# A change to a kernel

A Trainium2 kernel in Tile for eight cores. Each change is traced through the code before it is run; then its result is given, and at the end why.

## The inputs

From the reference program:

~~~python
D_MODEL = 2048
BATCH = 1
SEQ = 256
DEPTH = 1
CHUNK = 64
Q_BLOCK = 128
MIX_WIDTH = D_MODEL
MLA_HEADS = 8
MLA_Q_RANK = 512
MLA_KV_RANK = 256
MLA_NOPE_DIM = 128
MLA_ROPE_DIM = 64
MLA_V_DIM = 128
FOX_HEADS = 8
FOX_HEAD_DIM = 128
D_FF = 5632
MACARON_WEIGHT = 0.5
ROPE_THETA = 10000.0
EPS = 1e-6
N_MOD = 9
FOX_WIDTH = FOX_HEADS * FOX_HEAD_DIM
IN_SIZES = (MLA_Q_RANK, MLA_KV_RANK, MLA_ROPE_DIM, FOX_WIDTH, FOX_WIDTH, FOX_WIDTH, FOX_HEADS)
IN_WIDTH = sum(IN_SIZES)
IN_OFFSETS = tuple(int(v) for v in np.cumsum(IN_SIZES)[:-1])
kernel_name = "hybrid_mla_fox_macaron_adaln_block"
_drawn_inputs = setup_float32
def setup_float32(seed: int = 0) -> dict:
    key = jax.random.key(0)
    ks = jax.random.split(key, 32)
    f32 = jnp.float32
    L, D = DEPTH, D_MODEL
    def w(k, shape, fan_in, mult=1.0):
        return jax.random.normal(k, shape, f32) * (mult * fan_in ** -0.5)
    def gain(k, dim):
        return 1.0 + 0.05 * jax.random.normal(k, (L, dim), f32)
    return {
        "x": jax.random.normal(ks[0], (BATCH, SEQ, D), f32),
        "c": jax.random.normal(ks[1], (BATCH, D), f32),
        "w_ada": w(ks[2], (L, D, N_MOD * D), D, 0.5),
        "b_ada": 0.02 * jax.random.normal(ks[3], (L, N_MOD * D), f32),
        "g_ffn1_pre": gain(ks[4], D),
        "g_ffn1_post": gain(ks[5], D),
        "w1_gate": w(ks[6], (L, D, D_FF), D),
        "w1_up": w(ks[7], (L, D, D_FF), D),
        "w1_down": w(ks[8], (L, D_FF, D), D_FF),
        "g_mix_pre": gain(ks[9], D),
        "g_mix_post": gain(ks[10], D),
        "w_in": w(ks[11], (L, D, IN_WIDTH), D),
        "b_forget": jax.random.uniform(ks[12], (L, FOX_HEADS), f32, 1.0, 4.0),
        "g_q_a": gain(ks[13], MLA_Q_RANK),
        "w_uq": w(ks[14], (L, MLA_Q_RANK, MLA_HEADS * (MLA_NOPE_DIM + MLA_ROPE_DIM)), MLA_Q_RANK),
        "g_kv_a": gain(ks[15], MLA_KV_RANK),
        "w_ukv": w(ks[16], (L, MLA_KV_RANK, MLA_HEADS * (MLA_NOPE_DIM + MLA_V_DIM)), MLA_KV_RANK),
        "w_o": w(ks[17], (L, MIX_WIDTH, D), MIX_WIDTH),
        "g_ffn2_pre": gain(ks[18], D),
        "g_ffn2_post": gain(ks[19], D),
        "w2_gate": w(ks[20], (L, D, D_FF), D),
        "w2_up": w(ks[21], (L, D, D_FF), D),
        "w2_down": w(ks[22], (L, D_FF, D), D_FF),
    }
def setup_float32(seed=0):
    import zlib
    import numpy as np
    out = dict(_drawn_inputs(seed))
    spreads = {}
    factors = {'g_ffn1_pre': 5.306,
     'g_ffn1_post': 6.992,
     'g_mix_pre': 3.447,
     'g_mix_post': 3.882,
     'g_q_a': 8.0,
     'g_kv_a': 6.447,
     'g_ffn2_pre': 5.647,
     'g_ffn2_post': 8.0}
    for name, (base, spread) in spreads.items():
        noise = np.random.default_rng([zlib.crc32(name.encode()), seed]).standard_normal(out[name].shape)
        drawn = base * np.exp(spread * noise) if base else spread * noise
        out[name] = __import__('jax').numpy.asarray(drawn.astype(out[name].dtype))
    for name, factor in factors.items():
        out[name] = (out[name] * factor).astype(out[name].dtype)
    return out
def setup_inputs():
    return {k: jnp.asarray(v).astype(jnp.bfloat16) for k, v in setup_float32(0).items()}
~~~

## The kernel

This version passes the check below.

~~~python
import math
import numpy as np
import ml_dtypes
import concourse.bass as bass
from concourse import mybir
F32 = mybir.dt.float32
BF = mybir.dt.bfloat16
FH = mybir.dt.float16
AF = mybir.ActivationFunctionType
OP = mybir.AluOpType
AX = mybir.AxisListType
P = 128
D = 2048
KD = 16
NF = 6
EPS = 1e-6
AHEAD = 2.35
NEG = -1e30
def input_shard_spec():
    a = ("core_a", "core_b", "hbm")
    spec = {}
    for n in ("w1_gate", "w1_up", "w2_gate", "w2_up"):
        spec[n] = (None, None, a)
    for n in ("w1_down", "w2_down"):
        spec[n] = (None, a, None)
    return spec
def _consts():
    i = np.arange(P)
    ident = np.eye(P)
    chunk = np.where((i[None, :] // 64) <= (i[:, None] // 64), 0.0, NEG)
    causal = np.where(i[None, :] <= i[:, None], 0.0, NEG)
    cb = np.concatenate([ident, chunk, causal], axis=1).astype(ml_dtypes.bfloat16)
    s = -math.sqrt(128.0)
    tri = np.where(i[:, None] <= i[None, :], s, 0.0)
    u = np.concatenate([tri, np.full((P, P), s)], axis=1)
    half = 32
    inv = (np.float32(10000.0) ** (-np.arange(half, dtype=np.float32) / np.float32(half))).astype(np.float32)
    ang = np.arange(256, dtype=np.float32)[:, None] * inv[None, :]
    cos, sin = np.cos(ang).T, np.sin(ang).T
    c64 = np.concatenate([cos, cos], 0)
    s64 = np.concatenate([-sin, sin], 0)
    t2 = np.concatenate([c64, s64], 0)
    cf = t2.astype(np.float32)
    return cb, cf
def _sel():
    e = np.zeros((104, P))
    for i in range(64):
        e[40 + i, i] = 1.0
        e[40 + (i + 32) % 64, 64 + i] = 1.0
    return e.astype(np.float16)
def kernel(tc, ins, outs):
    nc = tc.nc
    out = outs[0]
    G = [list(range(8))]
    cbn, cfn = _consts()
    cb_d = nc.inline_tensor(cbn, name="cb")
    cf_d = nc.inline_tensor(cfn, name="cf")
    import contextlib
    with contextlib.ExitStack() as st:
        sb = st.enter_context(tc.sbuf_pool(name="sb", bufs=1))
        wk = st.enter_context(tc.sbuf_pool(name="wk", bufs=2))
        wad = st.enter_context(tc.sbuf_pool(name="wad", bufs=6))
        w1p = st.enter_context(tc.sbuf_pool(name="w1p", bufs=1))
        pg = st.enter_context(tc.psum_pool(name="pg", bufs=3))
        py = st.enter_context(tc.psum_pool(name="py", bufs=2))
        ps = st.enter_context(tc.psum_pool(name="ps", bufs=3))
        def T(shape, dt, name):
            return sb.tile(shape, dt, name=name, tag=name)
        def W(shape, dt, name):
            return wk.tile(shape, dt, name=name, tag=name)
        def V(shape, dt, name):
            return w1p.tile(shape, dt, name=name, tag=name)
        nc.scalar.preload_act_table_set("natural_log_exp_and_others")
        epst = T([P, 1], F32, "epst")
        nc.vector.memset(epst[:], EPS)
        def rsqrt(o, i, scale):
            nc.scalar.activation(o, i, AF.Ln, bias=epst[:], scale=scale)
            nc.scalar.activation(o, o, AF.Exp, scale=-0.5)
        def silu_mul(o, g, u, n):
            e = W([P, P], F32, "sg")
            nc.scalar.activation(e[0:n, :], g, AF.Exp, scale=-1.0)
            nc.scalar.activation(e[0:n, :], e[0:n, :], AF.Ln, bias=1.0)
            nc.scalar.activation(e[0:n, :], e[0:n, :], AF.Exp, scale=-1.0)
            nc.vector.tensor_mul(e[0:n, :], e[0:n, :], g)
            nc.vector.tensor_mul(o, e[0:n, :], u)
        st.enter_context(tc.manual_schedule(engines={mybir.EngineType.PE, mybir.EngineType.SP, mybir.EngineType.DVE, mybir.EngineType.Activation, mybir.EngineType.Pool}))
        yrecv = [[T([P, 8, 256], FH, f"yrecv{i}{a}") for a in range(2)] for i in range(2)]
        hall = [[T([P, 8, 256], FH, f"hall{i}{a}") for a in range(2)] for i in range(2)]
        vsets = [[0, 1], [2, 4], [3], [5], [7, 6], [8]]
        modall = [T([P, 8, len(v) * 2], F32, f"modall{i}") for i, v in enumerate(vsets)]
        latall = [T([104, 8, P], FH, f"latall{a}") for a in range(2)]
        wf = T([P, 8, 16], BF, "wf")
        shared = [t[:] for l in (*yrecv, *hall) for t in l] + [t[:] for t in (*modall[:5], *latall, wf)]
        nsem = 5 + 8 + 4 + 2 + 1
        ccst = st.enter_context(contextlib.ExitStack())
        cc = ccst.enter_context(tc.collective(replica_groups=G, shared_outs=shared, sems=nsem))
        semi = iter(cc.sems)
        def gather(dst, src, pattern):
            s = next(semi)
            i = cc.remote_dma_broadcast_einops(dst, src, remote_sem=s, repeat=pattern)
            cc.wait_inc(s, i, acquire=[dst])
        heavy = []
        mmo = [None]
        gate = [None]
        gates = []
        tiny = []
        def load(dst, src):
            i = nc.sync.dma_start(out=dst, in_=src)
            n = 2 * int(np.prod(dst.shape))
            us = 0.06 + n * max(1.0, 512 / (2 * dst.shape[-1])) / 360e3
            acc = 0.0
            for j, t in reversed(heavy):
                if acc >= AHEAD:
                    tc.add_manual_dep(i.ins, j.ins.name,
                                      mybir.DependencyInfo(mybir.DependencyClass.Sync, mybir.DependencyReason.DATA), reason="window")
                    break
                acc += t
            for gi in gates:
                tc.add_manual_dep(i.ins, gi.name, mybir.DependencyInfo(mybir.DependencyClass.Sync, mybir.DependencyReason.DATA), reason="gate")
            gates.clear()
            heavy.append((i, us))
            if tiny and len(heavy) > 16:
                tiny.pop(0)()
            return i
        cb = T([P, 3 * P], BF, "cb")
        nc.scalar.dma_start(out=cb[:], in_=cb_d[:, :])
        ident = cb[:, 0:P]
        identh_t = T([P, P], FH, "identh")
        nc.vector.tensor_copy(out=identh_t[:], in_=ident)
        identh = identh_t[:]
        chunkm = cb[:, P:2 * P]
        causalm = cb[:, 2 * P:3 * P]
        onesb_t = T([P, P], BF, "onesb")
        nc.vector.memset(onesb_t[:], 1.0)
        onesb = onesb_t[:]
        o256 = T([P, P], BF, "o256")
        nc.vector.memset(o256[:], 1.0 / 256)
        o512 = T([P, P], BF, "o512")
        nc.vector.memset(o512[:], 1.0 / 512)
        onesf_t = T([P, P], F32, "onesf")
        nc.vector.memset(onesf_t[:], 1.0)
        onesf = onesf_t[:]
        par = T([112, P], BF, "par")
        names = ["g_ffn1_pre", "g_ffn1_post", "g_mix_pre", "g_mix_post", "g_ffn2_pre", "g_ffn2_post"]
        nc.scalar.dma_start(out=par[0:16, :], in_=ins["c"][0, :].rearrange("(k p) -> k p", p=P))
        glr = T([8, 104], BF, "glr")
        nc.vector.memset(glr[:], 0.0)
        bown = T([9, 2, P], BF, "bown")
        bv = ins["b_ada"][0, :].rearrange("(j x) -> j x", j=9)
        x_tok = [wk.tile([P, D], BF, name="xtok", tag="big4") for a in range(2)]
        for a in range(2):
            load(x_tok[a][:], ins["x"][0, a * P:(a + 1) * P, :])
        pid = nc.sync.partition_id()
        pidv = nc.vector.partition_id()
        for n, name in enumerate(names):
            nc.gpsimd.dma_start(out=par[16 + n * 16:32 + n * 16, :], in_=ins[name][0, :].rearrange("(k p) -> k p", p=P))
        def load_ada(j):
            tt = []
            for h in range(2):
                t = wad.tile([P, 8, 256], BF, name="wada", tag="wada")
                tt.append(t)
                for e in range(2):
                    r0 = h * 1024 + e * 512
                    src = ins["w_ada"][0, r0:r0 + 512, bass.ds(pid * 256 + j * D, 256)]
                    load(t[:, e * 4:(e + 1) * 4, :], src.rearrange("(k p) c -> p k c", p=P))
            return tt
        wa = {0: load_ada(0), 1: load_ada(1)}
        nc.sync.dma_start(out=bown[:].rearrange("j c p -> j (c p)"), in_=bv[:, bass.ds(pid * 256, 256)])
        wA = T([P, KD, 768], BF, "wA")
        wB = T([P, KD, 640], BF, "wB")
        wd = T([P, 6, D], BF, "wd")
        nc.gpsimd.memset(wd[64:128, 2, :], 0.0)
        hT = [T([P, 6, P], FH, f"hT{a}") for a in range(2)]
        for a in range(2):
            nc.gpsimd.memset(hT[a][64:128, 2, :], 0.0)
        def load_gu(pre, nm, c0, n, t, off, kp):
            src = ins[f"{pre}_{nm}"][0, :, c0:c0 + n].rearrange("(k p) c -> p k c", p=P)
            for k in range(0, KD, kp):
                load(t[:, k:k + kp, off:off + n], src[:, k:k + kp, :])
                yield
        def load_d(pre, g):
            c = slice(g * 512, (g + 1) * 512)
            src = ins[f"{pre}_down"]
            load(wd[:, 0:2, c], src[0, 0:256, c].rearrange("(f p) c -> p f c", p=P))
            load(wd[0:64, 2, c], src[0, 256:320, c])
            load(wd[:, 3:5, c], src[0, 320:576, c].rearrange("(f p) c -> p f c", p=P))
            load(wd[:, 5, c], src[0, 576:704, c])
        def load_ffn(pre, ada=()):
            for _ in ffn_loads(pre, ada):
                pass
        def ffn_loads(pre, ada=()):
            for pt in (("gate", 0, 320, wA, 0, 4), ("up", 0, 256, wB, 0, 4), ("up", 256, 448, wA, 320, 2), ("gate", 320, 384, wB, 256, 2)):
                yield from load_gu(pre, *pt)
            for g in range(4):
                load_d(pre, g)
                yield
            for j in ada:
                wa[j] = load_ada(j)
                yield
        xo = T([32, D], BF, "xo")
        for a in range(2):
            nc.sync.dma_start(out=xo[a * 16:(a + 1) * 16, :], in_=ins["x"][0, bass.ds(pid * 16 + a * P, 16), :])
        wfo = T([P, 2, 8], BF, "wfo")
        bf_ = T([1, 2], BF, "bf_")
        gq, gkv = ins["g_q_a"], ins["g_kv_a"]
        cf = T([P, 2 * P], F32, "cf")
        sel = T([104, P], FH, "sel")
        sel_d = nc.inline_tensor(_sel(), name="seld")
        wfv = ins["w_in"][0, bass.ds(pid * 256, 256), 3904:3912].rearrange("(k p) c -> p k c", p=P)
        for d_, s_ in ((wfo[:], wfv), (bf_[0:1, 0:1], ins["b_forget"][0:1, bass.ds(pid, 1)]),
                       (glr[0:4, :], gq[0, 0:416].rearrange("(s p) -> s p", p=104)), (glr[4:5, 0:96], gq[0:1, 416:512]),
                       (glr[4:5, 96:104], gkv[0:1, 0:8]), (glr[5:7, :], gkv[0, 8:216].rearrange("(s p) -> s p", p=104)),
                       (glr[7:8, 0:40], gkv[0:1, 216:256]), (cf[:], cf_d[:, :]), (sel[:], sel_d[:, :])):
            tiny.append(lambda d_=d_, s_=s_: nc.sync.dma_start(out=d_, in_=s_))
        pT_ps = ps.tile([P, 112], BF, name="pT_ps", tag="ps")
        nc.tensor.transpose(pT_ps[:, 0:16], par[0:16, :], ident[0:16, 0:16])
        cond = T([P, 16], FH, "cond")
        ce = T([P, 16], F32, "ce")
        nc.scalar.activation(ce[:], pT_ps[:, 0:16], AF.Exp, scale=-1.0)
        nc.vector.tensor_scalar(out=ce[:], in0=ce[:], scalar1=1.0, scalar2=None, op0=OP.add)
        nc.vector.reciprocal(out=ce[:], in_=ce[:])
        nc.vector.tensor_mul(cond[:], ce[:], pT_ps[:, 0:16])
        pT2 = ps.tile([P, 112], BF, name="pT2", tag="ps")
        nc.tensor.transpose(pT2[:, :], par[:, :], ident[0:112, 0:112])
        gains = T([P, 6, 16], F32, "gains")
        nc.vector.tensor_copy(out=gains[:].rearrange("p a b -> p (a b)"), in_=pT2[:, 16:112])
        badaT = T([P, 9, 2], F32, "badaT")
        def load_bias():
            bT = ps.tile([P, 2, 10], BF, name="bT", tag="ps")
            for c in range(2):
                nc.tensor.transpose(bT[:, c, 0:9], bown[:, c, :], ident[0:9, 0:9])
            nc.vector.tensor_copy(out=badaT[:].rearrange("p j c -> p c j"), in_=bT[:, :, 0:9])
        rope2 = cf[:, :]
        modown = {}
        def modvec(j):
            i = [i for i, v in enumerate(vsets) if j in v][0]
            if i not in modown:
                modown[i] = W([P, 2 * len(vsets[i])], F32, f"modown{i}")
            n = vsets[i].index(j)
            pm = ps.tile([P, 2], F32, name="pm", tag="ps")
            for c in range(2):
                for k in range(KD):
                    mmo[0] = nc.tensor.matmul(pm[:, c:c + 1], lhsT=wa[j][k // 8][:, k % 8, c * P:(c + 1) * P],
                                     rhs=cond[:, k:k + 1], start=(k == 0), stop=(k == KD - 1))
            if j == 0:
                load_bias()
            nc.vector.tensor_add(modown[i][:, 2 * n:2 * n + 2], pm[:], badaT[:, j, :])
        def modsend(i):
            gather(modall[i][:], modown[i][:], "R p f -> S p R f")
        def mods(i):
            for j in vsets[i]:
                modvec(j)
            modsend(i)
        def mvec(j):
            for i, vs in enumerate(vsets):
                if j in vs:
                    n = vs.index(j)
                    return modall[i][:, :, 2 * n:2 * n + 2]
        def gain(i):
            return gains[:, i, :].rearrange("p (r c) -> p r c", c=2)
        def make_B(j_sc, gi, name):
            t = T([P, 8, 2], F32, name)
            nc.vector.scalar_tensor_tensor(out=t[:], in0=mvec(j_sc), scalar=1.0, in1=gain(gi), op0=OP.add, op1=OP.mult)
            return t[:].rearrange("p r c -> p (r c)")
        def make_A(j, gi, wgt, name):
            t = T([P, 8, 2], F32, name)
            nc.vector.scalar_tensor_tensor(out=t[:], in0=mvec(j), scalar=float(wgt), in1=gain(gi), op0=OP.mult, op1=OP.mult)
            return t[:].rearrange("p r c -> p (r c)")
        def make_S(j, name):
            t = T([P, 8, 2], F32, name)
            nc.vector.tensor_copy(out=t[:], in_=mvec(j))
            return t[:].rearrange("p r c -> p (r c)")
        xnT = [T([P, KD, P], FH, f"xnT{a}") for a in range(2)]
        h1 = xnT
        dgs = []
        for a in range(2):
            ss = W([P, 1], F32, "ss")
            junk = xnT[a][:].rearrange("p k t -> p (k t)").bitcast(BF)
            nc.scalar.activation(junk, x_tok[a][:], AF.Square, accum_out=ss[:])
            rs = W([P, 1], F32, "rs")
            rsqrt(rs[:], ss[:], 1.0 / D)
            dg = W([P, P], FH, "dg")
            nc.vector.tensor_scalar(out=dg[:], in0=ident, scalar1=rs[:], scalar2=None, op0=OP.mult)
            dgs.append(dg)
        def xprep(a, g):
            tp = py.tile([P, 4, P], F32, name="tp", tag="yp")
            for kk in range(4):
                k = g * 4 + kk
                nc.tensor.matmul(tp[:, kk, :], lhsT=x_tok[a][:, k * P:(k + 1) * P], rhs=dgs[a][:], start=True, stop=True)
            if g % 2 == 0:
                nc.scalar.copy(out=xnT[a][:, g * 4:(g + 1) * 4, :], in_=tp[:])
            else:
                nc.vector.tensor_copy(out=xnT[a][:, g * 4:(g + 1) * 4, :], in_=tp[:])
        xT = [T([P, KD, 16], F32, f"xT{a}") for a in range(2)]
        xx = [T([P, 16], F32, f"xx{a}") for a in range(2)]
        def own_x():
            tpo = ps.tile([P, KD, 32], BF, name="tpo", tag="ps")
            for k in range(KD):
                nc.tensor.transpose(tpo[:, k, :], xo[:, k * P:(k + 1) * P], ident[0:32, 0:32])
            for a in range(2):
                nc.vector.tensor_copy(out=xT[a][:], in_=tpo[:, :, a * 16:(a + 1) * 16])
        def colsums(sq, n):
            pst = ps.tile([P, n, 16], F32, name="pst", tag="ps")
            for k in range(KD):
                mmo[0] = nc.tensor.matmul(pst[:], lhsT=onesb, rhs=sq[:, :, k, :], start=(k == 0), stop=(k == KD - 1))
            return pst
        def own_xx():
            for a in range(2):
                sq = w1p.tile([P, 1, KD, 16], BF, name="xsq", tag="s3")
                nc.scalar.activation(sq[:, 0, :, :], xT[a][:], AF.Square)
                pst = colsums(sq[:], 1)
                nc.vector.tensor_copy(out=xx[a][:], in_=pst[:, 0, :])
        def warm(n):
            t = py.tile([P, 4, P], F32, name="warm", tag="yp")
            for _ in range(n):
                nc.tensor.matmul(t[:].rearrange("p a b -> p (a b)"), lhsT=ident, rhs=x_tok[0][:, 0:512], start=True, stop=True)
        for g in range(4):
            xprep(0, g)
        modvec(0)
        xprep(1, 0)
        xprep(1, 1)
        modvec(1)
        modsend(0)
        xprep(1, 2)
        xprep(1, 3)
        own_x()
        own_xx()
        B1 = make_B(1, 0, "B1")
        S1 = make_S(0, "S1")
        for a in range(2):
            for k in range(KD):
                if k % 4 == 2:
                    nc.scalar.activation(h1[a][:, k, :], xnT[a][:, k, :], AF.Identity, bias=S1[:, k:k + 1], scale=B1[:, k:k + 1])
                else:
                    (nc.gpsimd if k % 4 == 3 else nc.vector).tensor_scalar(
                        out=h1[a][:, k, :], in0=xnT[a][:, k, :], scalar1=B1[:, k:k + 1], scalar2=S1[:, k:k + 1], op0=OP.mult, op1=OP.add)
        def gate_up(f, hk, a):
            t = pg.tile([P, 2, P], F32, name="gu", tag="gu")
            gu_mm(f, hk, t, 0)
            gu_mm(f, hk, t, 1)
            gu_act(f, a, t)
        def gate_up_split(f, hk, a):
            t = pg.tile([P, 2, P], F32, name="gu", tag="gu")
            gu_mm(f, hk, t, 0)
            def rest():
                gu_mm(f, hk, t, 1)
                gu_act(f, a, t)
            return rest
        def gate_up2(hkf):
            tt = [pg.tile([P, 4, P], F32, name="gu2", tag="gu") for _ in range(2)]
            for a in range(2):
                for f in range(2):
                    gu_mm(f, hkf(a), tt[f][:, 2 * a:2 * a + 2, :], 0)
            for f in range(2):
                for a in range(2):
                    gu_mm(f, hkf(a), tt[f][:, 2 * a:2 * a + 2, :], 1)
                for a in range(2):
                    gu_act(f, a, tt[f][:, 2 * a:2 * a + 2, :])
        def gu_mm(f, hk, t, w):
            def mm(u, lf):
                for k in range(KD):
                    nc.tensor.matmul(t[:, u, :], lhsT=lf(k), rhs=hk(k), start=(k == 0), stop=(k == KD - 1))
            if f < 2:
                if w == 0:
                    mm(0, lambda k: wA[:, k, f * P:(f + 1) * P])
                else:
                    mm(1, lambda k: wB[:, k, f * P:(f + 1) * P])
            elif f == 2:
                if w == 0:
                    mm(0, lambda k: wA[:, k, 256:384])
            elif w == 0:
                mm(1, lambda k: wA[:, k, f * P:(f + 1) * P])
            else:
                mm(0, lambda k: wB[:, k, (f - 1) * P:f * P])
        def gu_act(f, a, t):
            if f == 2:
                silu_mul(hT[a][0:64, f, :], t[0:64, 0, :], t[64:128, 0, :], 64)
            else:
                silu_mul(hT[a][:, f, :], t[:, 0, :], t[:, 1, :], P)
        def proj_out(i, a, terms, fill=None, evac=None, step=2):
            ysend = wk.tile([P, 8, KD, 16], FH, name="ysend", tag="big4")
            for g in range(4):
                t = py.tile([P, 4, P], F32, name="yp", tag="yp")
                for jj in range(4):
                    dk = g * 4 + jj
                    for n, (lf, rhs) in enumerate(terms):
                        mmo[0] = nc.tensor.matmul(t[:, jj, :], lhsT=lf(dk), rhs=rhs, start=(n == 0), stop=(n == len(terms) - 1))
                src = t[:].rearrange("p k (s t) -> p k s t", s=8)
                dst = ysend[:, :, g * 4:(g + 1) * 4, :].rearrange("p s k t -> p k s t")
                if evac == "both":
                    nc.scalar.copy(out=dst[:, 0:2], in_=src[:, 0:2])
                    nc.vector.tensor_copy(out=dst[:, 2:4], in_=src[:, 2:4])
                else:
                    (evac or (nc.scalar.copy if g % 2 == 0 else nc.vector.tensor_copy))(out=dst, in_=src)
                if g % step == step - 1:
                    k0, k1 = (g + 1 - step) * 4, (g + 1) * 4
                    s = next(semi)
                    o = yrecv[i][a][:, :, k0 * 16:k1 * 16]
                    inc = cc.remote_dma_broadcast_einops(o, ysend[:, :, k0:k1, :].rearrange("p s k t -> p s (k t)"),
                                                         remote_sem=s, rearrange="R p S f -> S p R f")
                    cc.wait_inc(s, inc, acquire=[o])
                if fill:
                    fill(g)
            return yrecv[i][a]
        def go(g, n=1):
            for _ in range(n):
                next(g, None)
        def reduce_dve(yr):
            y = w1p.tile([P, KD, 16], F32, name="ysum", tag="xb")
            nc.vector.tensor_reduce(out=y[:].rearrange("p k t -> p (k t)"), in_=yr[:].rearrange("p r f -> p f r"),
                                    axis=AX.X, op=OP.add)
            return y
        def reduce(yr):
            yp = ps.tile([P, KD, 16], F32, name="ysum", tag="ps")
            for h in range(2):
                for r in range(8):
                    nc.tensor.matmul(yp[:, h * 8:(h + 1) * 8, :].rearrange("p k t -> p (k t)"), lhsT=identh,
                                     rhs=yr[:, r, h * 128:(h + 1) * 128], start=(r == 0), stop=(r == 7))
            return yp
        def bk(v):
            return v.unsqueeze(2).to_broadcast([P, KD, 16])
        def bt(v):
            return v.unsqueeze(1).to_broadcast([P, KD, 16])
        def exchange(yr, a, A, B, S, i):
            x, x2 = xT[a], xx[a]
            B = B() if callable(B) else B
            xb = V([P, KD, 16], F32, "xb")
            AB = W([P, KD], F32, "AB")
            nc.vector.tensor_mul(AB[:], A, B)
            nc.vector.tensor_mul(xb[:], x[:], bk(B))
            yield
            y = reduce(yr() if callable(yr) else yr)
            s3 = V([P, 3, KD, 16], BF, "s3")
            t = V([P, KD, 16], F32, "yA")
            tb = V([P, KD, 16], F32, "tb")
            yield
            nc.vector.tensor_mul(t[:], y[:], bk(A))
            nc.scalar.activation(s3[:, 0, :, :], y[:], AF.Square)
            nc.scalar.activation(s3[:, 2, :, :], t[:], AF.Square)
            nc.vector.tensor_mul(s3[:, 1, :, :], x[:], t[:])
            nc.vector.tensor_mul(tb[:], y[:], bk(AB[:]))
            yield
            pst = colsums(s3, 3)
            r = W([P, 16], F32, "r")
            rsqrt(r[:], pst[:, 0, :], 1.0 / D)
            u = W([P, 16], F32, "u")
            nc.vector.tensor_mul(u[:], pst[:, 2, :], r[:])
            nc.vector.scalar_tensor_tensor(out=u[:], in0=pst[:, 1, :], scalar=2.0, in1=u[:], op0=OP.mult, op1=OP.add)
            nc.vector.tensor_mul(u[:], u[:], r[:])
            nc.vector.tensor_add(x2[:], u[:], x2[:])
            r2 = W([P, 16], F32, "r2")
            rsqrt(r2[:], x2[:], 1.0 / D)
            nc.vector.tensor_mul(tb[:], tb[:], bt(r[:]))
            nc.vector.tensor_add(xb[:], xb[:], tb[:])
            yield
            gate[0] = nc.vector.tensor_mul(xb[:], xb[:], bt(r2[:])).ins
            ho = W([P, KD, 16], FH, "ho")
            nc.vector.tensor_add(ho[:], xb[:], bk(S() if callable(S) else S))
            gather(hall[i][a][:], ho[:].rearrange("p k t -> p (k t)"), "R p f -> S p R f")
            yield
            nc.vector.tensor_mul(t[:], t[:], bt(r[:]))
            nc.vector.tensor_add(x[:], x[:], t[:])
            yield
        def hk_of(i, a):
            v = hall[i][a][:].rearrange("p r (k t) -> p r k t", t=16)
            return lambda k: v[:, :, k, :]
        def down(i, a, fill=None, evac=None, step=2):
            return proj_out(i, a, [((lambda dk, f=f: wd[:, f, dk * P:(dk + 1) * P]), hT[a][:, f, :]) for f in range(6)], fill, evac, step)
        wi = T([P, KD, 512], BF, "wi")
        w_in = ins["w_in"]
        QS = [(s, slice(0, 96 if s == 4 else 104)) for s in range(5)]
        KVS = [(4, slice(0, 104)), (5, slice(0, 104)), (6, slice(0, 104)), (7, slice(0, 40))]
        nc.gpsimd.memset(wi[:, :, 105:128], 0.0)
        gl = T([104, 8], F32, "gl")
        def ld_in(c0, off, n, kp):
            src = w_in[0, :, off].rearrange("(k p) c -> p k c", p=P)
            for k in range(0, KD, kp):
                load(wi[:, k:k + kp, c0:c0 + n], src[:, k:k + kp, :])
        def load_lat():
            ld_in(1, bass.ds(pid * 104, 104), 104, 8)
        def load_fox(n):
            ld_in(128 + n * 128, bass.ds(pid * 128 + 832 + n * 1024, 128), 128, 4)
        wraw_t = []
        def load_up():
            wraw = wad.tile([P, 2048], BF, name="wraw", tag="wada")
            wq = wraw[:, 0:960].rearrange("p (s c) -> p s c", c=192)
            wk_ = wraw[:, 960:1984].rearrange("p (s c) -> p s c", c=256)
            v = ins["w_uq"][0, :, bass.ds(pid * 192, 192)]
            nc.sync.dma_start(out=wq[0:104, 0:4, :], in_=v[0:416].rearrange("(s p) c -> p s c", p=104))
            nc.sync.dma_start(out=wq[0:96, 4, :], in_=v[416:512])
            v = ins["w_ukv"][0, :, bass.ds(pid * 256, 256)]
            nc.sync.dma_start(out=wk_[96:104, 0, :], in_=v[0:8])
            nc.sync.dma_start(out=wk_[0:104, 1:3, :], in_=v[8:216].rearrange("(s p) c -> p s c", p=104))
            nc.sync.dma_start(out=wk_[0:40, 3, :], in_=v[216:256])
            wraw_t.extend([wq, wk_])
        wo = T([P, 2, D], BF, "wo")
        def load_wo():
            for n in range(2):
                for c in range(0, D, 1024):
                    load(wo[:, n, c:c + 1024], ins["w_o"][0, bass.ds(pid * 128 + n * 1024, 128), c:c + 1024])
        wuqt = []
        wkv = T([104, 4, 256], FH, "wkv")
        nc.gpsimd.memset(wkv[0:96, 0, :], 0.0)
        bsel = T([1, 1], F32, "bsel")
        def prep():
            wq, wk_ = wraw_t
            wuq = sb.tile([104, 5, 256], FH, name="wuq", tag="xnT0")
            wuqt.append(wuq)
            for s, rs in QS:
                nc.vector.tensor_scalar(out=wuq[rs, s, 0:192], in0=wq[rs, s, :], scalar1=gl[rs, s:s + 1], scalar2=None, op0=OP.mult)
            for rs, ss in ((slice(0, 104), slice(0, 4)), (slice(0, 96), slice(4, 5))):
                nc.vector.tensor_copy(out=wuq[rs, ss, 192:224], in_=wuq[rs, ss, 160:192])
                nc.vector.tensor_copy(out=wuq[rs, ss, 224:256], in_=wuq[rs, ss, 128:160])
            for s, rs in [(4, slice(96, 104))] + KVS[1:]:
                nc.vector.tensor_scalar(out=wkv[rs, s - 4, :], in0=wk_[rs, s - 4, :], scalar1=gl[rs, s:s + 1], scalar2=None, op0=OP.mult)
        o256m = sb.tile([104, P], BF, name="o256m", tag="par")
        nc.gpsimd.memset(o256m[:], 0.0)
        nc.gpsimd.memset(o256m[96:104, :], 1.0 / 256)
        def prep_g():
            gather(wf[:], wfo[:].rearrange("p k c -> p (k c)"), "R p f -> S p R f")
            tg = ps.tile([104, 8], BF, name="tg", tag="ps")
            nc.tensor.transpose(tg[:], glr[:], ident[0:8, 0:8])
            nc.vector.tensor_copy(out=gl[:], in_=tg[:])
        def prep_f():
            v = wf[:].rearrange("p r (k c) -> p (r k) c", c=8)
            nc.vector.tensor_copy(out=wi[:, :, 0:1], in_=v[:, :, bass.ds(pidv, 1)])
            nc.vector.tensor_copy(out=bsel[:], in_=bf_[0:1, 0:1])
        def h1k(a):
            return lambda k: h1[a][:, k, :]
        load_ffn("w1", (2, 4))
        load_up()
        wa[3] = load_ada(3)
        load_lat()
        for n in (2, 0, 1):
            load_fox(n)
        H = [h1k(0), h1k(1)]
        for a in range(2):
            for f in range(2):
                gate_up(f, H[a], a)
        for f in range(2, 6):
            gate_up(f, H[0], 0)
        prep_g()
        gate_up(2, H[1], 1)
        yrA = down(0, 0)
        modvec(2)
        modvec(4)
        modsend(1)
        gate_up(3, H[1], 1)
        A1, B2 = make_A(2, 1, 0.5, "A1"), make_B(4, 2, "B2")
        exA = exchange(yrA, 0, A1, B2, lambda: S2, 0)
        go(exA, 3)
        gate_up(4, H[1], 1)
        go(exA)
        modvec(3)
        modsend(2)
        S2 = make_S(3, "S2")
        go(exA)
        gate_up(5, H[1], 1)
        prep_f()
        prep()
        go(exA)
        kfT, vf, kn, kr, vm, lgf, nrow = [], [], [], [], [], [], []
        SCM = 1.0 / math.sqrt(192.0)
        SCF = 1.0 / math.sqrt(128.0)
        def softmax_p(S, n, scale):
            w = n * P
            mx = W([P, 1], F32, "mx")
            nc.vector.reduce_max(out=mx[:], in_=S[:, 0:w], axis=AX.X)
            nm = W([P, 1], F32, "nm")
            nc.vector.tensor_scalar(out=nm[:], in0=mx[:], scalar1=-scale, scalar2=None, op0=OP.mult)
            pr = V([P, 256], F32, "pr")
            sm = W([P, 1], F32, "sm")
            nc.scalar.activation(pr[:, 0:w], S[:, 0:w], AF.Exp, bias=nm[:], scale=scale, accum_out=sm[:])
            rc = W([P, 1], F32, "rc")
            nc.vector.reciprocal(out=rc[:], in_=sm[:])
            pb = W([P, 256], FH, "pb")
            nc.vector.tensor_scalar(out=pb[:, 0:w], in0=pr[:, 0:w], scalar1=rc[:], scalar2=None, op0=OP.mult)
            return pb
        def attend(pb, n, vs):
            pt = ps.tile([P, 2, P], FH, name="pt", tag="ps")
            for b in range(n):
                nc.tensor.transpose(pt[:, b, :], pb[:, b * P:(b + 1) * P], identh)
            pT = V([P, 2, P], FH, "pT")
            nc.vector.tensor_copy(out=pT[:, 0:n, :], in_=pt[:, 0:n, :])
            po = ps.tile([P, P], F32, name="po", tag="ps")
            for b in range(n):
                nc.tensor.matmul(po[:], lhsT=vs[b], rhs=pT[:, b, :], start=(b == 0), stop=(b == n - 1))
            oT = W([P, P], FH, "oT")
            nc.scalar.copy(out=oT[:], in_=po[:])
            return oT
        def mixer_half(a):
            hk = hk_of(0, a)
            def projT(c0, n):
                t = pg.tile([P, 2, P], F32, name="gu", tag="gu")
                for k in range(KD):
                    mm = nc.tensor.matmul(t[0:n, 0, :], lhsT=wi[:, k, c0:c0 + n], rhs=hk(k), start=(k == 0), stop=(k == KD - 1))
                    if k == 0:
                        lastmm[0] = mm.ins
                return t
            t = projT(0, 128)
            pe.insert(0, lastmm[0])
            lat = V([105, P], FH, "lat")
            nc.vector.tensor_copy(out=lat[:], in_=t[0:105, 0, :])
            f96 = slice(0, 1)
            z = V([P, P], F32, "z")
            nc.vector.tensor_scalar(out=z[f96, :], in0=t[f96, 0, :], scalar1=bsel[f96, :], scalar2=None, op0=OP.add)
            gather(latall[a][:], lat[1:105, :], "R p f -> S p R f")
            az = V([P, P], F32, "az")
            nc.scalar.activation(az[f96, :], z[f96, :], AF.Abs)
            nc.scalar.activation(az[f96, :], az[f96, :], AF.Exp, scale=-1.0)
            nc.scalar.activation(az[f96, :], az[f96, :], AF.Ln, bias=1.0)
            nc.vector.scalar_tensor_tensor(out=z[f96, :], in0=z[f96, :], scalar=0.0, in1=az[f96, :], op0=OP.min, op1=OP.subtract)
            nc.vector.tensor_scalar(out=z[f96, :], in0=z[f96, :], scalar1=-math.sqrt(128.0), scalar2=None, op0=OP.mult)
            ncum = T([P, P], F32, f"ncum{a}")
            nc.vector.tensor_tensor_scan(out=ncum[f96, :], data0=onesf[f96, :], data1=z[f96, :],
                                         initial=0.0 if a == 0 else nrow[0][f96, P - 1:P], op0=OP.mult, op1=OP.add)
            nrow.append(ncum)
            yield
            t = projT(384, 128)
            vT = V([P, P], FH, "vT")
            nc.vector.tensor_copy(out=vT[:], in_=t[:, 0, :])
            tv = ps.tile([P, P], FH, name="tv", tag="ps")
            nc.tensor.transpose(tv[:], vT[:], identh)
            v = T([P, P], FH, f"vf{a}")
            nc.vector.tensor_copy(out=v[:], in_=tv[:])
            vf.append(v)
            yield
            L = latall[a]
            wuq = wuqt[0]
            sq = V([104, 8, P], BF, "lsq")
            nc.scalar.activation(sq[:, 4:8, :], L[:, 4:8, :], AF.Square)
            nc.vector.tensor_mul(sq[:, 0:4, :], L[:, 0:4, :], L[:, 0:4, :])
            tk = pg.tile([P, 3, P], F32, name="pkv", tag="gu")
            tq = pg.tile([P, 2, P], F32, name="pq", tag="gu")
            pst = ps.tile([P, 2 * P + 1], F32, name="plat", tag="ps")
            nc.tensor.matmul(tk[:, 2, :], lhsT=sel[:], rhs=L[:, 7, :], start=True, stop=True)
            for s, rs in KVS:
                nc.tensor.matmul(pst[:, 0:P], lhsT=(o256m if s == 4 else o256)[rs, :], rhs=sq[rs, s, :], start=(s == 4), stop=(s == 7))
            for s, rs in KVS:
                nc.tensor.matmul(pst[:, 2 * P:2 * P + 1], lhsT=sq[rs, s, :], rhs=(o256m if s == 4 else o256)[rs, 0:1], start=(s == 4), stop=(s == 7))
            for s, rs in QS:
                nc.tensor.matmul(pst[:, P:2 * P], lhsT=o512[rs, :], rhs=sq[rs, s, :], start=(s == 0), stop=(s == 4))
            for s, rs in KVS:
                nc.tensor.matmul(tk[:, 0, :], lhsT=wkv[rs, s - 4, 0:P], rhs=L[rs, s, :], start=(s == 4), stop=(s == 7))
            for u in range(2):
                for s, rs in QS:
                    nc.tensor.matmul(tq[:, u, :], lhsT=wuq[rs, s, u * P:(u + 1) * P], rhs=L[rs, s, :], start=(s == 0), stop=(s == 4))
            for s, rs in KVS:
                nc.tensor.matmul(tk[:, 1, :], lhsT=L[rs, s, :], rhs=wkv[rs, s - 4, P:2 * P], start=(s == 4), stop=(s == 7))
            yield
            r = V([P, 2 * P + 1], F32, "lr")
            rsqrt(r[:], pst[:], 1.0)
            rr = V([P, P], F32, "rr")
            nc.vector.tensor_mul(rr[:], rope2[:, a * P:(a + 1) * P], r[:, P:2 * P])
            k1 = w1p.tile([P, P], F32, name="k1", tag="az")
            nc.vector.tensor_mul(k1[:], tk[:, 2, :], rope2[:, a * P:(a + 1) * P])
            kr_ = T([64, P], FH, f"kr{a}")
            nc.vector.tensor_add(kr_[:], k1[0:64, :], k1[64:128, :])
            kr.append(kr_)
            k_ = T([P, P], FH, f"kn{a}")
            nc.vector.tensor_mul(k_[:], tk[:, 0, :], r[:, 0:P])
            kn.append(k_)
            v_ = T([P, P], FH, f"vm{a}")
            nc.scalar.activation(v_[:], tk[:, 1, :], AF.Copy, scale=r[:, 2 * P:2 * P + 1])
            vm.append(v_)
            qm = V([P, P], FH, "qm")
            nc.vector.tensor_mul(qm[:], tq[:, 0, :], r[:, P:2 * P])
            rt = V([P, P], F32, "rt")
            nc.vector.tensor_mul(rt[:], tq[:, 1, :], rr[:])
            qr = V([64, P], FH, "qr")
            nc.vector.tensor_add(qr[:], rt[0:64, :], rt[64:128, :])
            yield
            t = projT(128, 128)
            qf = V([P, P], FH, "qf")
            nc.scalar.copy(out=qf[:], in_=t[:, 0, :])
            yield
            S = ps.tile([P, 256], F32, name="S", tag="ps")
            for b in range(a + 1):
                o = S[:, b * P:(b + 1) * P]
                nc.tensor.matmul(o, lhsT=qm[:], rhs=kn[b][:], start=True, stop=False)
                if b == a:
                    nc.tensor.matmul(o, lhsT=ident, rhs=chunkm, start=False, stop=False)
                nc.tensor.matmul(o, lhsT=qr[:], rhs=kr[b][:], start=False, stop=True)
            yield
            t = projT(256, 128)
            kf = T([P, P], FH, f"kf{a}")
            nc.scalar.copy(out=kf[:], in_=t[:, 0, :])
            kfT.append(kf)
            Sf = ps.tile([P, 256], F32, name="S", tag="ps")
            for b in range(a + 1):
                o = Sf[:, b * P:(b + 1) * P]
                nc.tensor.matmul(o, lhsT=qf[:], rhs=kfT[b][:], start=True, stop=False)
                if b == a:
                    nc.tensor.matmul(o, lhsT=ident, rhs=causalm, start=False, stop=False)
                nc.tensor.matmul(o, lhsT=onesf[f96, :], rhs=nrow[b][f96, :], start=False, stop=True)
            yield
            pbM = softmax_p(S, a + 1, SCM)
            yield
            pbF = softmax_p(Sf, a + 1, SCF)
            yield
            oM = attend(pbM, a + 1, [t[:] for t in vm])
            yield
            oF = attend(pbF, a + 1, [t[:] for t in vf])
            yield
            yr2[a] = proj_out(1, a, [((lambda dk: wo[:, 0, dk * P:(dk + 1) * P]), oM[:]),
                                     ((lambda dk: wo[:, 1, dk * P:(dk + 1) * P]), oF[:])], fillo.get(a), evac="both")
            yield
        yr2 = [None, None]
        lastmm, pe = [None], []
        fillo = {}
        mA, mB = mixer_half(0), mixer_half(1)
        def fillB(g):
            if g == 1:
                go(mA)
                gates.append(pe[0])
                wa[5] = load_ada(5)
                load_wo()
                wa[7] = load_ada(7)
                wa[6] = load_ada(6)
        yrB = down(0, 1, fillB, evac=nc.scalar.copy)
        w2l = ffn_loads("w2", (8,))
        exB = exchange(yrB, 1, A1, B2, S2, 0)
        go(mA, 9)
        go(exB, 2)
        modvec(5)
        modsend(3)
        go(mA, 1)
        go(exB)
        go(mA, 1)
        modvec(7)
        modvec(6)
        modsend(4)
        gates.append(mmo[0].ins)
        go(w2l, 8)
        go(exB, 2)
        A2 = make_A(5, 3, 1.0, "A2")
        B3, S3 = make_B(7, 4, "B3"), make_S(6, "S3")
        ex2A = exchange(yr2[0], 0, A2, B3, S3, 1)
        go(ex2A)
        go(exB)
        go(ex2A, 4)
        gates.append(gate[0])
        go(w2l, 1000)
        go(mB, 2)
        go(ex2A)
        h20, h21 = hk_of(1, 0), hk_of(1, 1)
        gate_up(0, h20, 0)
        go(mB, 4)
        gate_up(1, h20, 0)
        go(mB, 3)
        gate_up(2, h20, 0)
        go(mB, 3)
        ex2B = exchange(yr2[1], 1, A2, B3, S3, 1)
        go(ex2B)
        gate_up(3, h20, 0)
        gate_up(4, h20, 0)
        go(ex2B, 2)
        gate_up(5, h20, 0)
        go(ex2B, 2)
        go(ex2B)
        ccst.close()
        yrecv.append([sb.tile([P, 8, 256], FH, name=f"yr2{a}", tag=f"yrecv0{a}") for a in range(2)])
        fin = sb.tile([P, 2, D], BF, name="fin", tag="wi")
        cc = ccst.enter_context(tc.collective(replica_groups=G, shared_outs=[fin[:], modall[5][:]] + [t[:] for t in yrecv[2]], sems=11))
        semi = iter(cc.sems)
        def final(yr, a, parts):
            kp = KD // parts
            sq = V([P, 3, KD, 16], BF, "s3")
            yA = V([P, KD, 16], F32, "yA")
            ys = ps.tile([P, KD, 16], F32, name="ysum", tag="ps")
            pst = ps.tile([P, 16], F32, name="pst", tag="ps")
            for h in range(parts):
                c = slice(h * kp, (h + 1) * kp)
                for r in range(8):
                    nc.tensor.matmul(ys[:, c, :].rearrange("p k t -> p (k t)"), lhsT=identh,
                                     rhs=yr[:, r, h * kp * 16:(h + 1) * kp * 16], start=(r == 0), stop=(r == 7))
                nc.scalar.activation(sq[:, 0, c, :], ys[:, c, :], AF.Square)
                nc.vector.tensor_mul(yA[:, c, :], ys[:, c, :], A3[:, c].unsqueeze(2).to_broadcast([P, kp, 16]))
            for k in range(KD):
                nc.tensor.matmul(pst[:], lhsT=onesb, rhs=sq[:, 0, k, :], start=(k == 0), stop=(k == KD - 1))
            r = W([P, 16], F32, "r")
            rsqrt(r[:], pst[:], 1.0 / D)
            yield
            xf = W([P, KD, 16], BF, "xf")
            ob = sb.tile([16, KD, P], BF, name="ob", tag="xo")
            for g in range(2):
                c = slice(g * 8, (g + 1) * 8)
                nc.vector.tensor_mul(yA[:, c, :], yA[:, c, :], r[:].unsqueeze(1).to_broadcast([P, 8, 16]))
                nc.vector.tensor_add(xf[:, c, :], yA[:, c, :], xT[a][:, c, :])
                tp = ps.tile([16, 8, P], BF, name="tpf", tag="ps")
                for kk in range(8):
                    nc.tensor.transpose(tp[:, kk, :], xf[:, g * 8 + kk, :], ident)
                if g == 0:
                    nc.scalar.copy(out=ob[:, c, :], in_=tp[:])
                else:
                    nc.vector.tensor_copy(out=ob[:, c, :], in_=tp[:])
                cols = slice(g * 1024, (g + 1) * 1024)
                gather(fin[:, a, cols], ob[:, c, :].rearrange("t k p -> t (k p)"), "R t f -> S (R t) f")
                nc.sync.dma_start(out=out[0, a * P:(a + 1) * P, cols], in_=fin[:, a, cols])
            yield
        yr = down(2, 0)
        for f in range(3):
            gate_up(f, h21, 1)
        mods(5)
        A3 = make_A(8, 5, 0.5, "A3")
        gate_up(3, h21, 1)
        gate_up(4, h21, 1)
        fA = final(yr, 0, 2)
        gate_up(5, h21, 1)
        go(fA)
        fB = final(down(2, 1, lambda g: go(fA) if g == 0 else None, step=1), 1, 4)
        go(fB, 2)
~~~

## The check

Each version is built for the chip and then run in the instruction-level simulator with its race detector on. The run must end, and the outputs must be finite and agree with the reference within bounds. A version can fail by a data race, a semaphore race, a deadlock, NaN or inf, wrong values, a read of memory that it has not written, or a refusal by the build. The simulator fills memory that was never written with NaN and refuses most reads of bytes that still belong to an earlier tile. Tile gives a tile its slot at its first write; tiles of one tag take their slots in the order in which the code first writes them, while other ready work may be reordered; a deadlock over slots is found when the kernel is built.

## Change 1, to the kernel above

~~~diff
--- before.py
+++ after.py
@@ -164,8 +164,8 @@
                     src = ins["w_ada"][0, r0:r0 + 512, bass.ds(pid * 256 + j * D, 256)]
                     load(t[:, e * 4:(e + 1) * 4, :], src.rearrange("(k p) c -> p k c", p=P))
             return tt
+        nc.sync.dma_start(out=bown[:].rearrange("j c p -> j (c p)"), in_=bv[:, bass.ds(pid * 256, 256)])
         wa = {0: load_ada(0), 1: load_ada(1)}
-        nc.sync.dma_start(out=bown[:].rearrange("j c p -> j (c p)"), in_=bv[:, bass.ds(pid * 256, 256)])
         wA = T([P, KD, 768], BF, "wA")
         wB = T([P, KD, 640], BF, "wB")
         wd = T([P, 6, D], BF, "wd")
@@ -314,17 +314,15 @@
             t = py.tile([P, 4, P], F32, name="warm", tag="yp")
             for _ in range(n):
                 nc.tensor.matmul(t[:].rearrange("p a b -> p (a b)"), lhsT=ident, rhs=x_tok[0][:, 0:512], start=True, stop=True)
-        for g in range(4):
-            xprep(0, g)
+        xprep(0, 0)
+        xprep(0, 1)
         modvec(0)
-        xprep(1, 0)
-        xprep(1, 1)
+        xprep(0, 2)
+        xprep(0, 3)
         modvec(1)
         modsend(0)
-        xprep(1, 2)
-        xprep(1, 3)
-        own_x()
-        own_xx()
+        for g in range(4):
+            xprep(1, g)
         B1 = make_B(1, 0, "B1")
         S1 = make_S(0, "S1")
         for a in range(2):
@@ -421,24 +419,26 @@
             return v.unsqueeze(2).to_broadcast([P, KD, 16])
         def bt(v):
             return v.unsqueeze(1).to_broadcast([P, KD, 16])
-        def exchange(yr, a, A, B, S, i):
+        def exchange(yr, a, A, B, S, i, buf=None):
             x, x2 = xT[a], xx[a]
             B = B() if callable(B) else B
-            xb = V([P, KD, 16], F32, "xb")
+            if buf:
+                tri = sb.tile([P, 3, KD, 16], F32, name="tri", tag=buf)
+                xb, t, tb = (tri[:, n] for n in range(3))
+            else:
+                xb, t, tb = (V([P, KD, 16], F32, n)[:] for n in ("xb", "yA", "tb"))
             AB = W([P, KD], F32, "AB")
             nc.vector.tensor_mul(AB[:], A, B)
-            nc.vector.tensor_mul(xb[:], x[:], bk(B))
+            nc.vector.tensor_mul(xb, x[:], bk(B))
             yield
             y = reduce(yr() if callable(yr) else yr)
             s3 = V([P, 3, KD, 16], BF, "s3")
-            t = V([P, KD, 16], F32, "yA")
-            tb = V([P, KD, 16], F32, "tb")
-            yield
-            nc.vector.tensor_mul(t[:], y[:], bk(A))
+            yield
+            nc.vector.tensor_mul(t, y[:], bk(A))
             nc.scalar.activation(s3[:, 0, :, :], y[:], AF.Square)
-            nc.scalar.activation(s3[:, 2, :, :], t[:], AF.Square)
-            nc.vector.tensor_mul(s3[:, 1, :, :], x[:], t[:])
-            nc.vector.tensor_mul(tb[:], y[:], bk(AB[:]))
+            nc.scalar.activation(s3[:, 2, :, :], t, AF.Square)
+            nc.vector.tensor_mul(s3[:, 1, :, :], x[:], t)
+            nc.vector.tensor_mul(tb, y[:], bk(AB[:]))
             yield
             pst = colsums(s3, 3)
             r = W([P, 16], F32, "r")
@@ -450,16 +450,16 @@
             nc.vector.tensor_add(x2[:], u[:], x2[:])
             r2 = W([P, 16], F32, "r2")
             rsqrt(r2[:], x2[:], 1.0 / D)
-            nc.vector.tensor_mul(tb[:], tb[:], bt(r[:]))
-            nc.vector.tensor_add(xb[:], xb[:], tb[:])
-            yield
-            gate[0] = nc.vector.tensor_mul(xb[:], xb[:], bt(r2[:])).ins
+            nc.vector.tensor_mul(tb, tb, bt(r[:]))
+            nc.vector.tensor_add(xb, xb, tb)
+            yield
+            gate[0] = nc.vector.tensor_mul(xb, xb, bt(r2[:])).ins
             ho = W([P, KD, 16], FH, "ho")
-            nc.vector.tensor_add(ho[:], xb[:], bk(S() if callable(S) else S))
+            nc.vector.tensor_add(ho[:], xb, bk(S() if callable(S) else S))
             gather(hall[i][a][:], ho[:].rearrange("p k t -> p (k t)"), "R p f -> S p R f")
             yield
-            nc.vector.tensor_mul(t[:], t[:], bt(r[:]))
-            nc.vector.tensor_add(x[:], x[:], t[:])
+            nc.vector.tensor_mul(t, t, bt(r[:]))
+            nc.vector.tensor_add(x[:], x[:], t)
             yield
         def hk_of(i, a):
             v = hall[i][a][:].rearrange("p r (k t) -> p r k t", t=16)
@@ -527,9 +527,8 @@
             nc.vector.tensor_copy(out=bsel[:], in_=bf_[0:1, 0:1])
         def h1k(a):
             return lambda k: h1[a][:, k, :]
-        load_ffn("w1", (2, 4))
+        load_ffn("w1", (2, 4, 3))
         load_up()
-        wa[3] = load_ada(3)
         load_lat()
         for n in (2, 0, 1):
             load_fox(n)
@@ -537,6 +536,9 @@
         for a in range(2):
             for f in range(2):
                 gate_up(f, H[a], a)
+            if a == 0:
+                own_x()
+                own_xx()
         for f in range(2, 6):
             gate_up(f, H[0], 0)
         prep_g()
@@ -549,10 +551,10 @@
         A1, B2 = make_A(2, 1, 0.5, "A1"), make_B(4, 2, "B2")
         exA = exchange(yrA, 0, A1, B2, lambda: S2, 0)
         go(exA, 3)
+        modvec(3)
+        modsend(2)
         gate_up(4, H[1], 1)
         go(exA)
-        modvec(3)
-        modsend(2)
         S2 = make_S(3, "S2")
         go(exA)
         gate_up(5, H[1], 1)
@@ -682,6 +684,8 @@
                     nc.tensor.matmul(o, lhsT=ident, rhs=chunkm, start=False, stop=False)
                 nc.tensor.matmul(o, lhsT=qr[:], rhs=kr[b][:], start=False, stop=True)
             yield
+            pbM = softmax_p(S, a + 1, SCM)
+            yield
             t = projT(256, 128)
             kf = T([P, P], FH, f"kf{a}")
             nc.scalar.copy(out=kf[:], in_=t[:, 0, :])
@@ -694,8 +698,6 @@
                     nc.tensor.matmul(o, lhsT=ident, rhs=causalm, start=False, stop=False)
                 nc.tensor.matmul(o, lhsT=onesf[f96, :], rhs=nrow[b][f96, :], start=False, stop=True)
             yield
-            pbM = softmax_p(S, a + 1, SCM)
-            yield
             pbF = softmax_p(Sf, a + 1, SCF)
             yield
             oM = attend(pbM, a + 1, [t[:] for t in vm])
@@ -703,7 +705,7 @@
             oF = attend(pbF, a + 1, [t[:] for t in vf])
             yield
             yr2[a] = proj_out(1, a, [((lambda dk: wo[:, 0, dk * P:(dk + 1) * P]), oM[:]),
-                                     ((lambda dk: wo[:, 1, dk * P:(dk + 1) * P]), oF[:])], fillo.get(a), evac="both")
+                                     ((lambda dk: wo[:, 1, dk * P:(dk + 1) * P]), oF[:])], fillo.get(a))
             yield
         yr2 = [None, None]
         lastmm, pe = [None], []
@@ -720,12 +722,11 @@
         yrB = down(0, 1, fillB, evac=nc.scalar.copy)
         w2l = ffn_loads("w2", (8,))
         exB = exchange(yrB, 1, A1, B2, S2, 0)
-        go(mA, 9)
-        go(exB, 2)
+        go(mA, 8)
         modvec(5)
         modsend(3)
-        go(mA, 1)
-        go(exB)
+        go(mA, 3)
+        go(exB, 2)
         go(mA, 1)
         modvec(7)
         modvec(6)
@@ -735,28 +736,30 @@
         go(exB, 2)
         A2 = make_A(5, 3, 1.0, "A2")
         B3, S3 = make_B(7, 4, "B3"), make_S(6, "S3")
-        ex2A = exchange(yr2[0], 0, A2, B3, S3, 1)
-        go(ex2A)
+        ex2A = exchange(yr2[0], 0, A2, B3, S3, 1, "xnT1")
+        go(ex2A, 3)
         go(exB)
-        go(ex2A, 4)
+        go(ex2A, 2)
         gates.append(gate[0])
         go(w2l, 1000)
+        go(exB)
+        warm(8)
         go(mB, 2)
         go(ex2A)
         h20, h21 = hk_of(1, 0), hk_of(1, 1)
         gate_up(0, h20, 0)
-        go(mB, 4)
+        go(mB, 2)
         gate_up(1, h20, 0)
-        go(mB, 3)
+        go(mB, 5)
         gate_up(2, h20, 0)
-        go(mB, 3)
+        go(mB, 2)
+        gate_up(3, h20, 0)
+        go(mB, 1)
         ex2B = exchange(yr2[1], 1, A2, B3, S3, 1)
         go(ex2B)
-        gate_up(3, h20, 0)
         gate_up(4, h20, 0)
-        go(ex2B, 2)
         gate_up(5, h20, 0)
-        go(ex2B, 2)
+        go(ex2B, 4)
         go(ex2B)
         ccst.close()
         yrecv.append([sb.tile([P, 8, 256], FH, name=f"yr2{a}", tag=f"yrecv0{a}") for a in range(2)])
~~~

### Trace

1. Diff, in order.
 - The `bown` load moves ahead of `load_ada(0)` and `load_ada(1)` on SP.
 - `xprep`, `modvec(0)`, `modvec(1)` are reordered (tags `yp`, `ps`). `own_x`/`own_xx` move behind the first two `gate_up` calls (tags `ps`, `s3`).
 - `exchange` gets `buf`: `xb`, `t`, `tb` become APs, either three `V` tiles or thirds of `tri`.
 - `load_ada(3)` moves before `load_up` (tag `wada`, 6 slots).
 - `modvec(3)`/`modsend(2)` move before `gate_up(4, H[1], 1)`.
 - `softmax_p(S…)` moves before `projT(256, 128)`.
 - The mixer's `proj_out` loses `evac="both"`.
 - The steps of `mA`, `exB`, `ex2A`, `mB`, `ex2B` are redistributed. `ex2A` uses tag `xnT1`. `warm(8)` is called, reading `x_tok[0]`.

2. `bown`: `pid` and `bv` are both assigned above the new place. The reader is `load_bias` inside `modvec(0)`, traced later. Closed.

3. Prologue. `xprep(0, 0..1)`, `modvec(0)`, `xprep(0, 2..3)`, `modvec(1)`, `modsend(0)`, `xprep(1, 0..3)`: all eight `xprep` pairs still run before the `h1` loop reads `xnT`. `tp` rotates over two `yp` slots, each emptied by its own copy. `pm` and `bT` need two of three `ps` slots. Nothing before `B1` reads `modall[0]`.

4. `own_x`/`own_xx`: are `xT`, `xx` written before use? The first reader is `exA`, created after `down(0, 0)`; the write sits after `gate_up(1, H[0], 0)`. `xo` is loaded on SP before `load_ffn`, so no later SP instruction holds it up. `xsq` takes `s3`, whose next owner is `exA`. Closed.

5. `wada` slots. wa0 and wa1 fill four, wa2 the other two. wa4 needs `modvec(0)`, wa3 now needs `modvec(1)`; six slots then hold 2, 4, 3. `wraw` must wait for `modvec(2)`, where formerly a slot of wa1 was enough. SP stalls there, with `load_lat` and `load_fox` behind it. Does PE need any of those before `modvec(2)`? Before it stand `gate_up`, `prep_g`, `gate_up(2, H[1], 1)` and `down(0, 0)`, needing w1 weights, `wfo` and `glr`. The nine `tiny` entries pop one per load after the sixteenth; x and ada are 10 loads and `load_ffn` adds dozens, so all pop before `load_up`. `wi` is first multiplied in the mixer, `wraw` in `prep`. The SP stall therefore ends. wa5, wa7, wa6 are loaded in `fillB`, after modvec 2, 4, 3 and `prep`, so six slots are available.

6. `modvec(3)` earlier: wa3 is loaded before `wraw`, so it does not sit behind the stall. `S2` is still made before `exA`'s fifth step, which evaluates the lambda. `modsend` takes one semaphore each; the scope still uses 5 + 8 + 4 + 2 + 1 = 20.

7. `exchange` with APs. `tri[:, n]` is `[P, KD, 16]`, the shape of the former `t[:]`. `tri` needs 3·16·16·4 = 3072 bytes, against 16·128·2 = 4096 for `xnT1`. The old owner `h1[1]` is last read by `gate_up(5, H[1], 1)`, traced before `exB` exists. In the other branch the three tiles are `w1p` tags with one slot; `exA` has run 3+1+1+1 = 6 steps, so it is finished before `exB` writes them. Dtypes are unchanged. In the changed instructions operands stay in SBUF apart from `y`, which is PSUM and the only PSUM tensor of its instruction; the PSUM page's one-PSUM-input limit for VectorE is kept.

8. Step counts. `mA` has 12 steps: 1 in `fillB`, then 8 (to `pbF`), 3 (`oM`, `oF`, `proj_out`), then one that ends the generator. So `yr2[0]` is set before `ex2A` is created. `exB`: 2 + 2 + 1 + 1 = 6. `ex2A`: 3 + 2 + 1 = 6. `mB`: 2 + 2 + 5 + 2 + 1 = 12, before `ex2B` reads `yr2[1]`. `ex2B`: 1 + 4 + 1 = 6. No generator is left short.

9. Do `exB` and `ex2A` collide where they interleave? `exB` runs steps 3 and 4 before `ex2A` starts, so `s3` has been read by `colsums` before `ex2A` writes its own `s3`. `xb`, `t`, `tb` are separate through `tri`. Tag `r` has two slots: `exB`'s and `ex2A`'s are live together, with `exA`'s finished. `exB` step 5 now waits on DVE behind `ex2A` step 3, which needs `yrecv[1][0]` from every core; every core sent that in `mA` step 12, earlier in its own order. `mB` starts after `exB` step 5 has sent `hall[0][1]`. `gate[0]` is taken after `ex2A` step 5, so it names that instruction.

10. PSUM `ps` around there: `softmax_p(S…)` now empties `S` before `Sf` is written, so fewer slots are live. `y` of `exB` holds one slot over `modvec(7)` and `modvec(6)`, leaving two. `tk` and `tq` of `mB` are written in step 3 and read in step 4 with no `gate_up` between. Pool `pg` suffices.

11. Evacuation: with `evac=None` each group is copied whole, by ScalarE or VectorE alternately, all four `k` rows. `ysend` is completely written.

12. `warm(8)` reads `x_tok[0][:, 0:512]`. `x_tok` holds both slots of `big4` (`bufs=2`), and `ysend` uses the same tag. Does the late read hand over another tile's bytes? A tile's release depends on all its accessors, so `x_tok[0]` keeps its slot until `warm`, and its data is intact.

13. Then the question becomes a deadlock. Three `ysend` tiles are first written before `warm`: `down(0, 0)`, `down(0, 1)` and `mA`'s `proj_out`. `x_tok[1]` is last read by `xprep(1, 3)`, so one slot frees early. If slots come from a pool of free ones, `ysend` of `down(0, 0)` takes that slot; the second waits until the first one's sends have read it, the third likewise on the second. Those sends wait on copies already traced. `exA` and `mA` stand between, and none needs `warm`. The order is slow but acyclic. Were slots strictly rotating, the first `ysend` would need `x_tok[0]`'s slot, and `warm` stands behind it on PE: a cycle. Allocation is described as coming from a free pool, which favours the first reading; the allocator's code is not printed.

14. The `warm` tile itself: 4·128·4 = 2048 bytes, one bank. All eight matmuls use `start=True` with bf16 operands. Nobody reads it, and its `yp` slot frees after the last matmul.

15. Weighing. Everything but step 13 closes on printed lines. The riskiest new access is `rhs=x_tok[0][:, 0:512]` in `warm`, long after `ysend` began to use tag `big4`. It is protected by the release that follows all accessors, and `x_tok[1]`'s slot carries the three `ysend` tiles in turn. The forecast is a pass, with a slot deadlock at build as the main alternative.

Verdict before the run: it passes the check (chance of passing: 60 in 100).

### Result

The version passed the check.

## Why change 1 passed

A near version deadlocked:

~~~text
concourse.bass_interp.DeadlockException: Deadlock detected!
Tile xb_1845 (needed by I-1848, InstTensorTensor from kernel.py::428) is waiting for a slot of tag 'xb' (without tag= or offset=, a tile's tag is its name) of pool 'w1p' (bufs=1); all of that tag's slots are held by xb_1701.
If the tiles on a line above must be live at the same time, raise bufs= for their tag or give some of them another tag.
Core 0, ins I-1869, InstTensorTensor from kernel.py::435 deadlocked waiting for instruction I-1848, InstTensorTensor from kernel.py::428 to start in instruction I-1869
[cut]
~~~

From that version to this one:

~~~diff
--- before.py
+++ after.py
@@ -420,22 +420,24 @@
         def bt(v):
             return v.unsqueeze(1).to_broadcast([P, KD, 16])
-        def exchange(yr, a, A, B, S, i):
+        def exchange(yr, a, A, B, S, i, buf=None):
             x, x2 = xT[a], xx[a]
             B = B() if callable(B) else B
-            xb = V([P, KD, 16], F32, "xb")
+            if buf:
+                tri = sb.tile([P, 3, KD, 16], F32, name="tri", tag=buf)
+                xb, t, tb = (tri[:, n] for n in range(3))
+            else:
+                xb, t, tb = (V([P, KD, 16], F32, n)[:] for n in ("xb", "yA", "tb"))
             AB = W([P, KD], F32, "AB")
             nc.vector.tensor_mul(AB[:], A, B)
-            nc.vector.tensor_mul(xb[:], x[:], bk(B))
+            nc.vector.tensor_mul(xb, x[:], bk(B))
             yield
             y = reduce(yr() if callable(yr) else yr)
             s3 = V([P, 3, KD, 16], BF, "s3")
-            t = V([P, KD, 16], F32, "yA")
-            tb = V([P, KD, 16], F32, "tb")
-            yield
-            nc.vector.tensor_mul(t[:], y[:], bk(A))
+            yield
+            nc.vector.tensor_mul(t, y[:], bk(A))
             nc.scalar.activation(s3[:, 0, :, :], y[:], AF.Square)
-            nc.scalar.activation(s3[:, 2, :, :], t[:], AF.Square)
-            nc.vector.tensor_mul(s3[:, 1, :, :], x[:], t[:])
-            nc.vector.tensor_mul(tb[:], y[:], bk(AB[:]))
+            nc.scalar.activation(s3[:, 2, :, :], t, AF.Square)
+            nc.vector.tensor_mul(s3[:, 1, :, :], x[:], t)
+            nc.vector.tensor_mul(tb, y[:], bk(AB[:]))
             yield
             pst = colsums(s3, 3)
@@ -449,14 +451,14 @@
             r2 = W([P, 16], F32, "r2")
             rsqrt(r2[:], x2[:], 1.0 / D)
-            nc.vector.tensor_mul(tb[:], tb[:], bt(r[:]))
-            nc.vector.tensor_add(xb[:], xb[:], tb[:])
-            yield
-            gate[0] = nc.vector.tensor_mul(xb[:], xb[:], bt(r2[:])).ins
+            nc.vector.tensor_mul(tb, tb, bt(r[:]))
+            nc.vector.tensor_add(xb, xb, tb)
+            yield
+            gate[0] = nc.vector.tensor_mul(xb, xb, bt(r2[:])).ins
             ho = W([P, KD, 16], FH, "ho")
-            nc.vector.tensor_add(ho[:], xb[:], bk(S() if callable(S) else S))
+            nc.vector.tensor_add(ho[:], xb, bk(S() if callable(S) else S))
             gather(hall[i][a][:], ho[:].rearrange("p k t -> p (k t)"), "R p f -> S p R f")
             yield
-            nc.vector.tensor_mul(t[:], t[:], bt(r[:]))
-            nc.vector.tensor_add(x[:], x[:], t[:])
+            nc.vector.tensor_mul(t, t, bt(r[:]))
+            nc.vector.tensor_add(x[:], x[:], t)
             yield
         def hk_of(i, a):
@@ -735,5 +737,5 @@
         A2 = make_A(5, 3, 1.0, "A2")
         B3, S3 = make_B(7, 4, "B3"), make_S(6, "S3")
-        ex2A = exchange(yr2[0], 0, A2, B3, S3, 1)
+        ex2A = exchange(yr2[0], 0, A2, B3, S3, 1, "xnT1")
         go(ex2A, 3)
         go(exB)
~~~

The easiest place to break is the new interleaving. `ex2A` now runs three steps while `exB` has run only four. `exB` still has to execute `gate[0] = nc.vector.tensor_mul(xb, xb, bt(r2[:])).ins` and the `ho` addition, and then use `t` in its sixth step. All of this is on VectorE, which `manual_schedule` keeps in the written order.

In the near version `xb` was a `V` tile in pool `w1p`, with `bufs=1`. `ex2A`'s second instruction, the multiply after the one into `AB`, writes its own `xb` and stands ahead of the instructions that let `exB` release the only slot. The message says this: `xb_1845`, needed by I-1848, waits for a slot of tag 'xb' held by `xb_1701`. I-1869 waits behind I-1848; it is likely `ex2A`'s first multiply of step three. The rule comes from the message and the code: a one-slot tag cannot serve a second tile whose first write precedes the first tile's last use on one in-order engine.

Here `exchange(yr2[0], 0, A2, B3, S3, 1, "xnT1")` puts `xb`, `t` and `tb` into `tri`. Its 3072 bytes fit the 4096 of `xnT1`, whose former owner `h1[1]` is last read by `gate_up(5, H[1], 1)`, before `exB` starts. In the older passing kernel `exB` had run five steps before `ex2A` wrote `xb`.

On a chip. No chip run of this version is shown, and a pass in the simulator leaves that open.

The trace in hindsight. The forecast was right. Step 9 decided it: "`xb`, `t`, `tb` are separate through `tri`", with step 7 showing that the `xnT1` slot is free and large enough. Step 15 nevertheless ranked `x_tok[0]` in `warm` as the riskiest access; the near version's deadlock lies at `xb`. Recounted: `exB` 2+2+1+1 = 6, `ex2A` 3+2+1 = 6, `mA` 1+8+3 = 12 and one closing call, `mB` 2+2+5+2+1 = 12, semaphores 5+8+4+2+1 = 20. Step 13 rested on a guess about slot allocation; the build settles that `warm` does not lock `big4` here.

To carry over. When two generators that share one-slot tags are interleaved differently on a manually ordered engine, check for each such tag that the first generator's last use of the tile is written before the second's first write, or that the second has its own buffer whose old owner is finished.
